# A change to a kernel

A Trainium2 kernel in raw Bass. Each change is traced through the code before it is run; then its result is given, and at the end why.

## The inputs

From the reference program:

~~~python
D_MODEL = 2048
BATCH = 1
SEQ = 256
DEPTH = 1
DEC_BATCH = 1
DEC_SEQ = 64
PAST_LEN = 256
CHUNK = 64
N_HEADS = 8
QK_NOPE = 128
ROPE_DIM = 64
V_DIM = 128
Q_LORA = 512
KV_LORA = 512
ATTN_W = N_HEADS * V_DIM
CONV_CH = D_MODEL - ATTN_W
D_MIX = ATTN_W + CONV_CH
CONV_W = 3
D_IN = Q_LORA + KV_LORA + ROPE_DIM + 3 * CONV_CH
IN_SPLITS = (Q_LORA, Q_LORA + KV_LORA, Q_LORA + KV_LORA + ROPE_DIM,
             Q_LORA + KV_LORA + ROPE_DIM + CONV_CH, Q_LORA + KV_LORA + ROPE_DIM + 2 * CONV_CH)
N_GROUPS = 4
EXPERTS_PER_GROUP = 8
N_EXPERTS = N_GROUPS * EXPERTS_PER_GROUP
TOP_K = 2
D_FF_EXPERT = 512
MOE_BLOCK = 128
QBLK = 128
ROPE_THETA = 10000.0
EPS = 1e-6
ATTN_SCALE = (QK_NOPE + ROPE_DIM) ** -0.5
kernel_name = 'hymba_mla_shortconv_hiermoe_stream_step'
~~~

The reference program's inputs, by name, type and shape:

~~~text
x_prompt: float32 [1, 256, 2048]
x_sample: float32 [1, 64, 2048]
cache_kv_latent: float32 [1, 1, 256, 512]
cache_k_rope: float32 [1, 1, 256, 64]
state_conv: float32 [1, 1, 2, 1024]
norm_mix: float32 [1, 2048]
w_in: float32 [1, 2048, 4160]
norm_q: float32 [1, 512]
w_uq: float32 [1, 512, 1536]
norm_kv: float32 [1, 512]
w_uk: float32 [1, 512, 8, 128]
w_uv: float32 [1, 512, 8, 128]
conv_w: float32 [1, 3, 1024]
norm_attn_out: float32 [1, 1024]
norm_conv_out: float32 [1, 1024]
w_o: float32 [1, 2048, 2048]
norm_ffn: float32 [1, 2048]
w_router_group: float32 [1, 2048, 4]
b_router_group: float32 [1, 4]
w_router_expert: float32 [1, 2048, 4, 8]
b_router_expert: float32 [1, 4, 8]
w_gate: float32 [1, 32, 2048, 512]
w_up: float32 [1, 32, 2048, 512]
w_down: float32 [1, 32, 512, 2048]
norm_final: float32 [2048]
~~~

## The kernel

This version passes the check below. Parts that the changes do not touch are left out, as marked.

~~~python
from contextlib import ExitStack
import concourse.bass as bass
from concourse import mybir
F32 = mybir.dt.float32
F32R = mybir.dt.float32r
I32 = mybir.dt.int32
U32 = mybir.dt.uint32
ALU = mybir.AluOpType
ACT = mybir.ActivationFunctionType
AX = mybir.AxisListType.X
P = 128
D = 2048
SEQ, DEC, PAST = 256, 64, 256
T = SEQ + DEC
TILES = ((0, 128), (128, 128), (256, 64))
CHUNK = 64
H = 8
NOPE, ROPE, VD = 128, 64, 128
QKD = NOPE + ROPE
QL, KL = 512, 512
CH = 1024
NCH = CH // P
KC = D // P
LC = QL // P
KEYS = T + PAST
G, EPG = 4, 8
NE = G * EPG
# ... lines 28 to 32 left out
SLOTS = 6
SLOT = 4096
# ... lines 35 to 40 left out
C_ALL = C_SIN + T
P_MIX, P_Q, P_KV, P_CONV, P_AO, P_CO, P_ST = 0, 16, 20, 24, 48, 56, 64
P_ALL = 80
W_CQ, W_KV, W_KR, W_CONV, W_UV, W_PAIR, W_O = 0, 2, 4, 5, 17, 18, 22
# ... lines 45 to 51 stand in the diff
    p += [("kr", W_KR, 0, ROPE)]
    for j in range(NCH // 2):
        p += [(f"{name}{2 * j + i}", W_CONV + 3 * j + k, P * i, P) for k, name in enumerate("ChB") for i in range(2)]
    return p
KT = ((0, 128), (128, 128), (256, 128), (384, 128), (512, 64))
def psum_jobs():
    jobs = [("par", "act")]
    jobs += [(f"xt{i}_{k}", "dve") for k in range(4) for i in range(3)]
    jobs += [(f"cq{m}", "act") for m in range(LC)] + [(f"ckv{m}", "act") for m in range(LC)]
    jobs += [("kr", "act"), ("cc0", "act"), ("cc1", "act"), ("ckr", "act"), ("krdup", "dve"), ("krrot", "dve")]
    for j in range(NCH // 2):
# ... lines 63 to 69 left out
    def pair_jobs(p):
        return ([(f"qr{p}", "act")] + [(f"q{2 * p + i}", "act") for i in range(2)]
                + [(f"K{2 * p}_0", "dve"), (f"qrot{p}", "dve"), (f"K{2 * p}_1", "dve")]
                + [(f"K{2 * p + 1}_{s}", "dve") for s in range(2)])
    jobs += pair_jobs(0)
    for p in range(H // 2):
        jobs += [(f"S{2 * p + i}{s}", "act") for i in range(2) for s in "ab"]
        if p + 1 < H // 2:
# ... lines 78 to 80 left out
    for n in range(4):
        jobs += [(f"wo{n}_{i}", "dve") for i in range(3)]
# ... lines 83 to 86 left out
def trunk_layer_kernel(nc: bass.Bass, a):
# ... lines 88 to 90 left out
    for name, engine in jobs:
        drain_count[name] = 1 + sum(1 for n, e in jobs[:job_index[name]] if e == engine)
    splits = projections()
    split_index = {name: u for u, (name, _, _, _) in enumerate(splits)}
    with ExitStack() as ctx:
        def sb(name, shape, dt=F32):
            return ctx.enter_context(nc.sbuf_tensor(name, shape, dt))
        def sem(name):
            return ctx.enter_context(nc.semaphore(name))
        ring_at = -(-nc.sbuf_base // 32) * 32
        ring = sb("ring", [P, SLOTS, SLOT])
        assert nc.sbuf_base == ring_at + 4 * SLOTS * SLOT
        hreg = sb("hreg", [P, 3 * D])
        r2 = sb("r2", [P, 3 * D])
        assert nc.sbuf_base == ring_at + 4 * (SLOTS * SLOT + 6 * D)
        parts_at = ring_at + 4 * SPLIT_SLOTS * SLOT
        hreg_at = ring_at + 4 * SLOTS * SLOT
        w_hi = nc.alloc_sbuf_tensor_at("w_hi", [P, 2, KC, P], F32R, offset=parts_at)
        w_lo = nc.alloc_sbuf_tensor_at("w_lo", [P, 2, KC, P], F32R, offset=parts_at + 4 * 2 * KC * P)
# ... lines 110 to 128 stand in the diff
        sq_q = mix[:, 0:4, :]
        sq_kv = mix[:, 4:8, :]
        cstage = work[:, 0:2 * KL].rearrange("p (i l) -> p i l", i=2)
        ckrstage = work[:, 1024:1280].rearrange("p (i r) -> p i r", i=2)
        csb = work[:, 0:2 * T].rearrange("p (i t) -> p i t", i=2)
        UE = T + 4
        uext = work[:, 640:640 + NCH * UE].rearrange("p (c u) -> p c u", c=NCH)
        cv = work[:, 3232:3232 + UE - 2]
# ... lines 137 to 143 stand in the diff
        xss, xsd, xrs = small[:, 32:35], small[:, 35:38], small[:, 38:41]
        okv = mflat[:, 0:3 * KL].rearrange("p (i l) -> p i l", i=3)
        okr = mflat[:, 1536:1536 + 3 * ROPE].rearrange("p (i r) -> p i r", i=3)
        oul = hreg[0:32, 5120:5120 + P]
# ... lines 148 to 160 left out
        xn = r2[:, :].rearrange("p (i c q) -> p i c q", i=3, c=KC)
        wr = cq[:, :, :].rearrange("p c t -> p (c t)")[:, 0:KC * 36].rearrange("p (c e) -> p c e", c=KC)
        brow = cq[:, :, :].rearrange("p c t -> p (c t)")[:, 576:612]
        gain = ckv[:, :, :].rearrange("p c t -> p (c t)")[:, 0:D]
# ... lines 165 to 189 left out
        cmp = work[:, w0 + 576:w0 + 576 + NE * (MAXB - 1)].rearrange("p (e j) -> p e j", e=NE)
        w0 += 576 + NE * (MAXB - 1)
        extra, xincl, xexcl = (work[:, w0 + NE * k:w0 + NE * k + NE] for k in range(3))
        w0 += 3 * NE
        i8 = sb("i8", [P, 2, 3, 8], U32)
        assert w0 <= 2560, w0
# ... lines 196 to 202 left out
        xx = mflat[:, 4160:4672].rearrange("p (c j s) -> p c j s", c=4, j=4)
# ... lines 204 to 207 left out
        pick = work[:, 3328:3712].rearrange("p (i s) -> p i s", i=3)
        pickr = work[:, 3712:4096].rearrange("p (i s) -> p i s", i=3)
        gpick = work[:, 4096:4480].rearrange("p (i s) -> p i s", i=3)
        eqx = work[:, 4480:4672].rearrange("p (i k s) -> p i k s", i=3, k=2)
# ... lines 212 to 217 stand in the diff
        psum_full = sem("psum_full")
        drained = {"act": sem("drained_act"), "dve": sem("drained_dve")}
        s_ones = sem("s_ones")
        xT_hi_ready, xT_lo_ready = sem("xT_hi_ready"), sem("xT_lo_ready")
        w_hi_ready, w_lo_ready = sem("w_hi_ready"), sem("w_lo_ready")
        x_squared, x_rooted, x_scaled = sem("x_squared"), sem("x_rooted"), sem("x_scaled")
        ssq_full, rooted, normed = sem("ssq_full"), sem("rooted"), sem("normed")
        kr_ready, conv_squared, heads_summed = sem("kr_ready"), sem("conv_squared"), sem("heads_summed")
        sq_summed, pool_step = sem("sq_summed"), sem("pool_step")
        ulast_ready = sem("ulast_ready")
        q_ready, max_ready, p_ready = sem("q_ready"), sem("max_ready"), sem("p_ready")
        wo_half_used = sem("wo_half_used")
        s_xagain, s_router, s_gffn, s_gfin = sem("s_xagain"), sem("s_router"), sem("s_gffn"), sem("s_gfin")
        hg_ready, h_squared, logits_full = sem("hg_ready"), sem("h_squared"), sem("logits_full")
        hot_ready, route_in, route_act, route_pe = sem("hot_ready"), sem("route_in"), sem("route_act"), sem("route_pe")
        routed = sem("routed")
        dve_step = sem("dve_step")
        conv_summed = sem("conv_summed")
        gates_ready, x_gates = sem("gates_ready"), sem("x_gates")
        pick_ready, gathered, g_copied, transposed = sem("pick_ready"), sem("gathered"), sem("g_copied"), sem("transposed")
        xg_ready, weights_used, h_copied, folded = sem("xg_ready"), sem("weights_used"), sem("h_copied"), sem("folded")
        silu_ready, hT_ready, y_copied = sem("silu_ready"), sem("hT_ready"), sem("y_copied")
# ... lines 240 to 246 stand in the diff
        s_out, s_stage, s_final = sem("s_out"), sem("s_stage"), sem("s_final")
        xp, xs = a["x_prompt"][0], a["x_sample"][0]
        x_src = (xp[0:128, :], xp[128:256, :], xs)
        w_in = a["w_in"][0].rearrange("(c p) n -> p c n", p=P)
# ... lines 251 to 256 left out
        def full(name):
            return job_index[name] + 1
        def claim(pe, name):
            n = job_index[name] - RB
            if n >= 0:
                before, engine = jobs[n]
                pe.wait_ge(drained[engine], drain_count[before])
            return bank(name)
        def slot_count(n):
            return 32 * sum(1 for k in range(n + 1) if slot_of_item(k) == slot_of_item(n))
        def expert_count(s):
            return 32 * (1 + sum(1 for k in range(W_END) if slot_of_item(k) == s))
        def wslot(n):
            return ring[:, slot_of_item(n), :]
        def w_raw(u, half):
# ... lines 272 to 277 stand in the diff
                return n, [(v[:, k:k + 8, :], w_in[:, k:k + 8, first:first + count]) for k in (0, 8)], last
            for m in range(2):
                yield cols(W_CQ + m, 256 * m, 256, f"cq{2 * m + 1}")
            for m in range(2):
# ... lines 282 to 284 left out
            for j in range(NCH // 2):
                for k, (first, job) in enumerate(((base + CH, "C"), (base + 2 * CH, "h"), (base, "B"))):
                    yield cols(W_CONV + 3 * j + k, first + 256 * j, 256, f"{job}{2 * j + 1}")
            v = wslot(W_UV).rearrange("p (c n) -> p c n", c=LC)
            yield W_UV, [(v[:, k:k + 2, :], w_uv[:, k:k + 2, :]) for k in (0, 2)], "V4_1"
            for p in range(H // 2):
                s = wslot(W_PAIR + p)
                yield W_PAIR + p, [
                    (s[:, 0:1536].rearrange("p (c n) -> p c n", c=LC), w_uq[:, :, 2 * QKD * p:2 * QKD * (p + 1)]),
                    (s[:, 1536:2560].rearrange("p (c n) -> p c n", c=LC), w_uk[:, :, 256 * p:256 * (p + 1)]),
                ], f"K{2 * p + 1}_1"
            for n in range(4):
                for half in range(2):
                    v = wslot(W_O + 2 * n + half).rearrange("p (c n) -> p c n", c=8)
                    k0 = 8 * (1 - half)
                    yield W_O + 2 * n + half, [
                        (v[:, k:k + 4, :], w_o[:, k0 + k:k0 + k + 4, 512 * n:512 * n + 512]) for k in (0, 4)
                    ], (f"half{n}" if half == 0 else f"wo{n}_2")
        w1 = list(phase1_weights())
        assert [n for n, _, _ in w1] == list(range(W_END))
# ... lines 305 to 312 left out
        def late_loads(sp):
            sp.wait_ge(psum_full, full(f"K{H - 1}_1"))
            for i in range(4):
                v = a["w_router_group"][0].rearrange("(i p c) e -> i p c e", p=P, c=4)
                sp.dma_start(wr[:, 4 * i:4 * i + 4, 0:G], v[i]).then_inc(s_router, 16)
                v = a["w_router_expert"][0].rearrange("(i p c) g e -> i p c (g e)", p=P, c=4)
                sp.dma_start(wr[:, 4 * i:4 * i + 4, G:G + NE], v[i]).then_inc(s_router, 16)
            sp.dma_start(brow[:, 0:G], a["b_router_group"].to_broadcast([P, G])).then_inc(s_router, 16)
            sp.dma_start(brow[:, G:G + NE],
                         a["b_router_expert"].rearrange("a g e -> a (g e)").to_broadcast([P, NE])).then_inc(s_router, 16)
            sp.dma_start(gain, a["norm_ffn"].to_broadcast([P, D])).then_inc(s_gffn, 16)
            sp.wait_ge(psum_full, full(f"PV{H - 1}"))
            sp.wait_ge(s_stage, 64)
            sp.wait_ge(ssq_full, 4)
            for i, (t0, tn) in enumerate(TILES):
                sp.dma_start(xtile[0:tn, i, :], x_src[i]).then_inc(s_xagain, 16)
        used_by = {n: last for n, _, last in w1}
        item_before = {}
        holder = {s: None for s in range(SLOTS)}
        for n in range(W_END):
            item_before[n] = holder[slot_of_item(n)]
            holder[slot_of_item(n)] = n
        def wait_slot_free(sp, last):
            if last in split_index:
                sp.wait_ge(w_lo_ready, 2 * split_index[last] + 2)
            elif last.startswith("half"):
                sp.wait_ge(wo_half_used, int(last[4:]) + 1)
            else:
                sp.wait_ge(psum_full, full(last))
        block = ctx.enter_context(nc.Block())
        @block.sync
        def _(sp):
            sp.dma_start(xtile[:, 0, :], x_src[0]).then_inc(s_x[0], 16)
            sp.dma_start(xtile[:, 1, :], x_src[1]).then_inc(s_x[1], 16)
            sp.dma_start(xtile[0:64, 2, :], x_src[2]).then_inc(s_x[2], 16)
            sp.dma_start(const[:, :], a["const"]).then_inc(s_const, 16)
# ... lines 349 to 370 stand in the diff
            for i, (t0, tn) in enumerate(TILES):
                sp.wait_ge(fin_ready, i + 1)
                out = a["y_prompt"][0][t0:t0 + tn, :] if i < 2 else a["y_sample"][0]
                sp.dma_start(out, xtile[0:tn, i, :]).then_inc(s_final, 16)
            sp.wait_ge(s_final, 48)
            sp.wait_ge(s_out, 64)
            sp.wait_ge(s_stage, 64)
        @block.gpsimd
        def _(pool):
# ... lines 380 to 389 left out
            for which, (squares, last) in enumerate(((sq_q, "cq3"), (sq_kv, "ckv3"))):
                pool.wait_ge(drained["act"], drain_count[last])
                for m in range(1, LC):
                    ins = pool.tensor_tensor(squares[:, 0, :], squares[:, 0, :], squares[:, m, :], ALU.add)
                    if m < LC - 1:
# ... lines 395 to 413 left out
            running_sum(acc_conv, NCH, lambda c: pool.wait_ge(conv_squared, c + 1), conv_summed)
# ... lines 415 to 420 left out
            running_sum(acc_att, H, lambda h: pool.wait_ge(drained["act"], drain_count[f"PV{h}"]), heads_summed)
            pool.wait_ge(hg_ready, 12)
            pool.dma_start(gain, a["norm_final"].rearrange("(a d) -> a d", a=1).to_broadcast([P, D])).then_inc(s_gfin, 16)
        @block.tensor
        def _(pe):
            def wait_weights(n):
                pe.wait_ge(slot_full[slot_of_item(n)], slot_count(n))
# ... lines 428 to 440 left out
            def project(name):
# ... lines 442 to 444 left out
                for c in range(KC):
# ... lines 446 to 449 left out
                    hi, lo = w_hi[:, u % 2, c, 0:width], w_lo[:, u % 2, c, 0:width]
# ... lines 451 to 479 left out
            for j in range(NCH // 2):
# ... lines 481 to 485 left out
                if j == 0:
                    pe.wait_ge(normed, 2 * LC)
# ... lines 488 to 497 left out
            wait_weights(W_UV)
# ... lines 499 to 511 left out
            def queries_and_keys(p):
                wait_weights(W_PAIR + p)
# ... lines 514 to 535 left out
            def scores(h):
# ... lines 537 to 539 left out
                pe.wait_ge(drained["dve"], drain_count[f"K{h}_1"])
# ... lines 541 to 571 left out
            pe.wait_ge(normed, 2 * LC)
# ... lines 573 to 575 left out
            for p in range(H // 2):
                scores(2 * p)
                scores(2 * p + 1)
                if p + 1 < H // 2:
# ... lines 580 to 583 left out
                    attend(h)
            def output(n):
                b = [claim(pe, f"wo{n}_{i}") for i in range(3)]
                for half in range(2):
# ... lines 588 to 606 stand in the diff
                                                 start=half == 0 and j == 1, stop=final)
                            if final:
                                last.then_inc(psum_full, 1)
                            elif j == 7:
# ... lines 611 to 666 left out
            def gate_up(x, s):
                w = ring[:, s, :].rearrange("p (m c n) -> p m c n", m=2, c=4)
                for c in (0, 2):
                    for m in range(2):
                        for o in range(2):
                            r = B * (2 * m + o)
                            last = pe.matmul(ps[r:r + B, 2, :], x[:, c + o, s, :], w[:, m, c + o, :],
                                             start=s == 0 and c == 0, stop=s == 3 and c == 2)
                return last
# ... lines 676 to 679 left out
            def down(s):
                w = ring[:, s, :].rearrange("p (c n) -> p c n", c=2)
                for c in range(2):
                    for j in range(4):
                        last = pe.matmul(ps[B * j:B * (j + 1), 4, :], hT[:, 2 * (s - 4) + c, :], w[:, c, 512 * j:512 * j + 512],
                                         start=s == 4 and c == 0, stop=s == 5 and c == 1)
                return last
            def combine(gates, rows, full_sem, free_sem, value):
                for u in range(12):
# ... lines 689 to 692 left out
                    pe.matmul(ps[0:tn, 5 + u % 3, :], gates[:, t0:t0 + tn], rows[n], start=True, stop=True).then_inc(full_sem, 1)
            def extra_blocks(q, comb_before, e):
                count = pe.value_load(tables[0:1, 1, bass.ds(e, 1)], min_val=1, max_val=MAXB)
                with pe.If(count > 1):
                    before = pe.value_load(tables[0:1, 0, bass.ds(e, 1)], min_val=0, max_val=64)
                    with pe.Fori(1, count) as k:
                        x = before + k
                        pe.wait_ge(x_pick, x)
                        pe.wait_ge(gt_copied, q + 1)
                        gather(pickrx, slice(0, B), x_gathered)
                        pe.wait_ge(x_copied, x)
                        pe.wait_ge(xg_ready, e + 2)
                        gathered_T(x_transposed)
                        pe.wait_ge(x_gates, x)
# ... lines 707 to 725 stand in the diff
            gathered_T(transposed)
            pe.wait_ge(routed, 3)
            with pe.Fori(0, NE // 4) as q:
                comb_before = q * 12 + 1
                for b in range(4):
                    e = q * 4 + b
                    pe.wait_ge(xg_ready, e + 1)
                    for s in range(4):
                        pe.wait_ge(slot_full[s], e * 32 + expert_count(s))
                        gate_up(xg, s).then_inc(weights_used, 1)
                    if b == 3:
                        pe.wait_ge(pick_ready, q + 2)
                    cols = slice(B * ((b + 1) % 4), B * ((b + 1) % 4) + B)
# ... lines 739 to 749 left out
                    for s in (4, 5):
                        pe.wait_ge(slot_full[s], e * 32 + expert_count(s))
                        if s == 4 and b:
                            pe.wait_ge(y_copied, e)
                        down(s).then_inc(weights_used, 1)
# ... lines 755 to 757 left out
                drained_extra = pe.value_load(tables[0:1, 2, bass.ds(q * 4 + 3, 1)], min_val=12, max_val=12 * 64)
# ... lines 759 to 761 left out
        def _(act):
# ... lines 763 to 766 left out
            for first, src, n in loads:
                act.dma_start(par_rows[first:first + n, :], src.rearrange("a (c p) -> (a c) p", p=P)).then_inc(s_par, 16)
            act.wait_ge(s_ones, 2)
            act.activation(small[:, 63:64], eps_col, ACT.Sqrt)
            for i, (t0, tn) in enumerate(TILES):
# ... lines 772 to 774 left out
                act.activation(xsd[0:tn, i:i + 1], xss[0:tn, i:i + 1], ACT.Sqrt, bias=eps_col[0:tn, :], scale=1.0 / D).then_inc(x_rooted, 1)
            act.wait_ge(psum_full, full("par"))
            drain("par", act.copy(par[:, :], bank("par")[:, 0:P_ALL]))
            def split_hi(u):
# ... lines 779 to 781 left out
                act.wait_ge(slot_full[slot_of_item(n)], slot_count(n))
                if u >= 2:
                    act.wait_ge(psum_full, full(splits[u - 2][0]))
                for half in range(2):
                    act.copy(w_hi[:, u % 2, 8 * half:8 * half + 8, 0:width], w_raw(u, half)).then_inc(w_hi_ready, 1)
            for k in range(4):
                for i, (t0, tn) in enumerate(TILES):
                    act.wait_ge(drained["dve"], drain_count[f"xt{i}_{k}"])
                    act.copy(xT_hi[:, 4 * k:4 * k + 4, t0:t0 + tn], xT_raw[:, (3 * k + i) % 2, :, 0:tn]).then_inc(xT_hi_ready, 1)
# ... lines 791 to 794 left out
            def latent(name, dst, sqd):
                for m in range(LC):
# ... lines 797 to 800 left out
                    act.wait_ge(psum_full, full(f"{name}{m}"))
# ... lines 802 to 806 left out
            act.wait_ge(psum_full, full("kr"))
            drain("kr", act.copy(kraw, bank("kr")[0:ROPE, 0:T]))
            for i in range(2):
                act.wait_ge(psum_full, full(f"cc{i}"))
                drain("cc", act.copy(ckv[:, :, T + P * i:T + P * (i + 1)], bank(f"cc{i}").rearrange("p (c k) -> p c k", c=LC)))
            act.wait_ge(psum_full, full("ckr"))
            drain("ckr", act.copy(krt[:, T:T + 256], bank("ckr")[:, 0:256]))
            def conv_square(c):
# ... lines 815 to 817 left out
                act.activation(sq[:, c % 2, :], mix[:, 8 + c, :], ACT.Square).then_inc(conv_squared, 1)
            for j in range(NCH // 2):
                for i in range(2):
                    split_hi(split_index[f"C{2 * j + i}"] + 2)
                    act.wait_ge(psum_full, full(f"C{2 * j + i}"))
                    if j:
                        act.wait_ge(drained["dve"], drain_count[f"h{2 * (j - 1) + i}"])
                    drain("C", act.copy(csb[:, i, :], bank(f"C{2 * j + i}")[:, 0:T]))
                    if j == i == 0:
                        act.wait_ge(ssq_full, 2)
                        act.wait_ge(normed, LC)
# ... lines 829 to 834 left out
                if j == 0:
                    for i, (t0, tn) in enumerate(TILES):
                        act.wait_ge(psum_full, full(f"okv{i}"))
                        drain("okv", act.copy(okv[0:tn, i, :], bank(f"okv{i}")[0:tn, :]))
                    act.wait_ge(psum_full, full("okr"))
                    act.copy(okr[:, 0:2, :], bank("okr")[:, 0:2 * ROPE].rearrange("p (i r) -> p i r", i=2))
                    drain("okr", act.copy(okr[0:64, 2, :], bank("okr")[0:64, 2 * ROPE:3 * ROPE]))
            for k, (k0, kn) in enumerate(KT):
                for v in range(2):
                    act.wait_ge(psum_full, full(f"V{k}_{v}"))
                    drain("V", act.copy(vals[0:kn, k, 512 * v:512 * v + 512], bank(f"V{k}_{v}")[0:kn, :]))
# ... lines 846 to 849 left out
            act.wait_ge(normed, 2 * LC)
            root_of("conv", ps[:, SSQ_BANK, 0:T], CH)
            act.wait_ge(psum_full, full("ulast"))
            drain("ulast", act.copy(oul, bank("ulast")[0:32, 0:P]))
            def queries(p):
                act.wait_ge(psum_full, full(f"qr{p}"))
                if p:
                    act.wait_ge(q_ready, p)
                drain("qr", act.copy(qraw, bank(f"qr{p}")[:, 0:T]))
                for i in range(2):
                    act.wait_ge(psum_full, full(f"q{2 * p + i}"))
                    drain("q", act.copy(qt[:, p % 2, i, :], bank(f"q{2 * p + i}")[:, 0:T]))
            def exps(h):
# ... lines 863 to 865 left out
                if h >= 2:
                    act.wait_ge(psum_full, full(f"PT{h - 2}b"))
# ... lines 868 to 875 left out
            def head_out(h):
                if h == 0:
                    act.wait_ge(s_out, 64)
                act.wait_ge(psum_full, full(f"PV{h}"))
                b = bank(f"PV{h}")
                act.copy(mix[:, h, :], b[:, 0:T])
# ... lines 882 to 898 stand in the diff
                    if n or i:
                        act.wait_ge(h_squared, 3 * n + i)
                    act.activation(junk[0:tn, :], xtile[0:tn, i, 512 * n:512 * n + 512], ACT.Square,
                                   accum_out=hss[0:tn, i, n:n + 1]).then_inc(h_squared, 1)
            def router_copies(n):
                for i, (t0, tn) in enumerate(TILES):
                    act.wait_ge(psum_full, full(f"rt{n}_{i}"))
                    u = 3 * n + i
# ... lines 907 to 916 stand in the diff
            act.activation(hsd, hsum, ACT.Sqrt, bias=eps_col[:, :], scale=1.0 / D).then_inc(route_act, 1)
            act.wait_ge(route_in, 2)
            act.activation(gx, gx, ACT.Exp).then_inc(route_act, 1)
            act.wait_ge(route_in, 3)
            act.activation(ev, dv, ACT.Exp).then_inc(route_act, 1)
            def copy_gathered(src_full, value, signal):
                act.wait_ge(src_full, value)
                act.copy(gsb, ps[:, 0, :]).then_inc(signal, 1)
            def copy_xT(dst, src_full, value, signal):
                act.wait_ge(src_full, value)
                act.copy(dst.rearrange("p c j s -> p (c j s)"), ps[:, 1, :]).then_inc(signal, 1)
            def copy_gate_up(signal):
                act.copy(hsb.rearrange("p c q -> p q c"), ps[:, 2, :].rearrange("p (q c) -> p q c", c=4)).then_inc(signal, 1)
            def silu(signal):
                act.activation(sil, ps[:, 3, 0:256].rearrange("p (c m s) -> p c m s", c=4, m=2)[:, :, 0, :], ACT.Silu).then_inc(signal, 1)
            def copy_result(rows, signal):
                for j in range(4):
                    last = act.copy(rows[j], ps[B * j:B * (j + 1), 4, :])
                last.then_inc(signal, 1)
            def extra_blocks(e):
                count = act.value_load(tables[0:1, 1, bass.ds(e, 1)], min_val=1, max_val=MAXB)
                with act.If(count > 1):
                    before = act.value_load(tables[0:1, 0, bass.ds(e, 1)], min_val=0, max_val=64)
                    with act.Fori(1, count) as k:
                        x = before + k
                        copy_gathered(x_gathered, x, x_copied)
                        copy_xT(xx, x_transposed, x, x_ready)
# ... lines 944 to 954 stand in the diff
            act.wait_ge(routed, 3)
            with act.Fori(0, NE // 4) as q:
                for b in range(4):
# ... lines 958 to 964 left out
                    if b == 0:
                        act.wait_ge(gt_full, q + 1)
                        act.wait_ge(comb_added, q * 12 + 1)
                        act.copy(gT, ps[:, 0, 0:T]).then_inc(gt_copied, 1)
# ... lines 969 to 971 left out
            used = act.value_load(tables[0:1, 2, NE - 1:NE], min_val=12, max_val=12 * 64)
            act.wait_ge(x_added, used)
            for i, (t0, tn) in enumerate(TILES):
                act.wait_ge(comb_added, 12 * (NE // 4 - 1) + 4 * (i + 1) + 1)
                act.activation(r2[0:tn, D * i:D * (i + 1)], xtile[0:tn, i, :], ACT.Square, accum_out=xss[0:tn, i:i + 1]).then_inc(fin_squared, 1)
                act.wait_ge(fin_squared, i + 1)
                act.activation(xsd[0:tn, i:i + 1], xss[0:tn, i:i + 1], ACT.Sqrt, bias=eps_col[0:tn, :], scale=1.0 / D).then_inc(fin_rooted, 1)
        @block.vector
        def _(dve):
# ... lines 981 to 994 left out
            def xT_low(v):
# ... lines 996 to 998 left out
                dve.tensor_tensor(xT_lo[:, 4 * k:4 * k + 4, t0:t0 + tn], xT_raw[:, v % 2, :, 0:tn],
                                  xT_hi[:, 4 * k:4 * k + 4, t0:t0 + tn].bitcast(F32), ALU.subtract).then_inc(xT_lo_ready, 1)
            def xT_jobs(first, end):
                for v in range(first, end):
# ... lines 1003 to 1006 left out
                    dve.wait_ge(psum_full, full(f"xt{i}_{k}"))
# ... lines 1008 to 1012 left out
            def split_lo(u):
# ... lines 1014 to 1016 left out
                for half in range(2):
                    dve.wait_ge(w_hi_ready, 2 * u + half + 1)
                    f = slice(8 * half, 8 * half + 8)
                    dve.tensor_tensor(w_lo[:, u % 2, f, 0:width], w_raw(u, half), w_hi[:, u % 2, f, 0:width].bitcast(F32),
                                      ALU.subtract).then_inc(w_lo_ready, 1)
# ... lines 1022 to 1031 left out
            def scale_chunks(which, chunks, gains):
                dve.wait_ge(rooted, which)
                link(dve.reciprocal(rs, rs))
                for m, dst in enumerate(chunks):
                    dve.scalar_tensor_tensor(dst, dst, par[:, gains + m:gains + m + 1], rs, ALU.mult, ALU.mult).then_inc(normed, 1)
            def rotate(out, plain, swapped, a_, b_, name):
                if name == "krrot":
                    dve.wait_ge(psum_full, full("krdup"))
# ... lines 1040 to 1042 left out
                dve.wait_ge(psum_full, full(name))
# ... lines 1044 to 1049 left out
            rotate(krt[:, 0:T], bank("krdup")[:, 0:T], bank("krrot")[:, 0:T], rot_a, rot_b, "krrot").then_inc(kr_ready, 1)
# ... lines 1051 to 1056 left out
            def conv_input(c):
                dve.wait_ge(psum_full, full(f"h{c}"))
# ... lines 1059 to 1061 left out
                drain("h", dve.tensor_tensor(uext[:, c, SEQ + 4:UE], b[:, SEQ:T], csb[:, c % 2, SEQ:T], ALU.mult))
                dve.wait_ge(drained["dve"], drain_count[f"h{c}"])
            def conv(c):
                tap = [par[:, P_CONV + NCH * j + c:P_CONV + NCH * j + c + 1] for j in range(3)]
                link(dve.tensor_scalar(cv, uext[:, c, 2:UE], tap[2], None, ALU.mult))
                for j in (1, 0):
                    link(dve.scalar_tensor_tensor(cv, uext[:, c, j:j + UE - 2], tap[j], cv, ALU.mult, ALU.add))
                dve.wait_ge(psum_full, full(f"B{c}"))
                b = bank(f"B{c}")
                link(dve.tensor_tensor(mix[:, 8 + c, 0:SEQ], b[:, 0:SEQ], cv[:, 0:SEQ], ALU.mult))
                drain("B", dve.tensor_tensor(mix[:, 8 + c, SEQ:T], b[:, SEQ:T], cv[:, SEQ + 2:UE - 2], ALU.mult))
                dve.wait_ge(drained["dve"], drain_count[f"B{c}"])
            for j in range(NCH // 2):
# ... lines 1075 to 1083 left out
            link(dve.tensor_copy(ulast[:, 0:2, :], uext[:, :, SEQ:SEQ + 2].rearrange("p c k -> p k c")))
# ... lines 1085 to 1091 left out
            scale_chunks(3, [mix[:, 8 + c, :] for c in range(NCH)], P_CO)
            def keys(p):
                for i in range(2):
                    for s, (k0, kn) in enumerate(((0, 256), (256, 320))):
                        name = f"K{2 * p + i}_{s}"
                        dve.wait_ge(psum_full, full(name))
                        drain(name, dve.tensor_copy(kt[:, p % 2, i, k0:k0 + kn], bank(name)[:, 0:kn]))
# ... lines 1099 to 1104 stand in the diff
                dve.wait_ge(psum_full, full(f"S{h}b"))
                for out, src in ((mx[i][0:64, 0:1], a_[0:64, 0:64]), (mx[i][64:128, 0:1], a_[64:128, 0:128]),
                                 (mx[i][0:64, 1:2], a_[0:64, 128:320]), (mx[i][64:128, 1:2], a_[64:128, 128:384])):
# ... lines 1108 to 1117 left out
            def probs_T(h):
                pt = ptb[h % 2]
                dve.wait_ge(psum_full, full(f"PT{h}a"))
                drain("PTa", dve.tensor_copy(pt[:, 0:384], bank(f"PT{h}a")[:, 0:384]))
                dve.wait_ge(psum_full, full(f"PT{h}b"))
                dve.tensor_copy(pt[:, 384:512], bank(f"PT{h}b")[:, 0:128])
                drain("PTb", dve.tensor_copy(pt[0:64, 512:576], bank(f"PT{h}b")[0:64, 128:192]))
            keys(0)
            for p in range(H // 2):
                for h in (2 * p, 2 * p + 1):
# ... lines 1128 to 1144 stand in the diff
                    h, b = xtile[0:tn, i, f], bank(name)
                    if i < 2:
                        drain(name, dve.tensor_tensor(h, b, h, ALU.add))
                    else:
                        link(dve.tensor_tensor(h, b[0:64, :], h, ALU.add))
                        drain(name, dve.tensor_tensor(h, b[64:128, :], h, ALU.add))
# ... lines 1151 to 1155 left out
            dve.tensor_reduce(hsum, hss, AX, ALU.add).then_inc(route_in, 1)
# ... lines 1157 to 1160 left out
            for i, (t0, tn) in enumerate(TILES):
                b = ps[0:tn, ACC_BANK, 36 * i:36 * i + 36]
                for dst, c0, cn in ((lg, 0, G), (le, G, NE)):
                    last = dve.scalar_tensor_tensor(dst[0:tn, i, 0:cn], b[:, c0:c0 + cn], hrs[0:tn, i:i + 1],
                                                    brow[0:tn, c0:c0 + cn], ALU.mult, ALU.add)
# ... lines 1166 to 1172 left out
            dve.tensor_tensor(gx, lg[:, :, 0:G], m8[:, :, 0:1].to_broadcast([P, 3, G]), ALU.subtract).then_inc(route_in, 1)
# ... lines 1174 to 1187 left out
            dve.tensor_tensor(dv, v8[:, :, 1], v8[:, :, 0], ALU.subtract).then_inc(route_in, 1)
# ... lines 1189 to 1192 left out
            dve.tensor_tensor(hot2, hot[:, :, 0, :], hot[:, :, 1, :], ALU.add).then_inc(hot_ready, 1)
# ... lines 1194 to 1210 left out
            def pick_tokens(link, where, width, eq, pick, pickr, gpick, signal, gates_signal):
# ... lines 1212 to 1216 left out
                dve.tensor_tensor(gpick, eq[:, :, 0, :], eq[:, :, 1, :], ALU.add).then_inc(gates_signal, 1)
            def add_results(full_sem, value, signal):
                for u in range(12):
# ... lines 1220 to 1223 left out
                    dve.tensor_tensor(h, ps[0:tn, 5 + u % 3, :], h, ALU.add).then_inc(signal, 1)
# ... lines 1225 to 1228 left out
            def extra_blocks(e):
                count = dve.value_load(tables[0:1, 1, bass.ds(e, 1)], min_val=1, max_val=MAXB)
                with dve.If(count > 1):
                    before = dve.value_load(tables[0:1, 0, bass.ds(e, 1)], min_val=0, max_val=64)
                    with dve.Fori(1, count) as k:
                        x = before + k
# ... lines 1235 to 1239 left out
                        link_x(dve.tensor_scalar(dest, dest, float(-B), None, ALU.add))
                        pick_tokens(link_x, dest, B, eqx, pickx, pickrx, gpickx, x_pick, x_gates)
                        assert done[0] == x_links
                        dve.wait_ge(x_silu, x)
                        times_up(x_hT)
                        add_results(x_full, lambda v: before * 12 + (k * 12 + v - 12), x_added)
            pick_tokens(link, place, P, eq, pick, pickr, gpick, pick_ready, gates_ready)
            dve.wait_ge(route_pe, 2)
            link(dve.tensor_tensor(cmp, ps[:, ACC_BANK, 0:NE].unsqueeze(2).to_broadcast([P, NE, MAXB - 1]),
                                   const[:, C_THR:C_THR + MAXB - 1].unsqueeze(1).to_broadcast([P, NE, MAXB - 1]), ALU.is_gt))
            link(dve.tensor_reduce(extra, cmp, AX, ALU.add))
            link(dve.tensor_tensor_scan(xincl, extra, extra, 0.0, ALU.add, ALU.bypass))
            link(dve.tensor_tensor(xexcl, xincl, extra, ALU.subtract))
# ... lines 1253 to 1258 stand in the diff
            dve.sem_inc(x_step, x_links)
            links = 12
            dve.wait_ge(routed, 3)
            with dve.Fori(0, NE // 4) as q:
# ... lines 1263 to 1267 left out
                for b in range(4):
                    e = q * 4 + b
                    link_q(dve.tensor_copy(dest, placex))
                    link_q(dve.tensor_scalar(placex, placex, -512.0, None, ALU.add))
                    if b == 3:
                        dve.wait_ge(gathered, q * 4 + 4)
                        dve.wait_ge(gt_full, q + 1)
                        link_q(dve.tensor_scalar(place, place, float(-P), None, ALU.add))
# ... lines 1276 to 1279 left out
                assert done[0] == links, done
# ... lines 1281 to 1287 left out
def shape_constants():
# ... lines 1289 to 1291 left out
    half = ROPE // 2
# ... lines 1293 to 1333 left out
~~~

## The check

Each version is built for the chip and then run in the instruction-level simulator with its race detector on. The run must end, and the outputs must be finite and agree with the reference within bounds. A version can fail by a data race, a semaphore race, a deadlock, NaN or inf, wrong values, a read of memory that it has not written, or a refusal by the build. The simulator fills memory that was never written with NaN and refuses most reads of bytes that still belong to an earlier tile.

## Change 1, to the kernel above

~~~diff
--- before.py
+++ after.py
@@ -45,7 +45,7 @@
 W_END = 30
 SPLIT_SLOTS = 4
 def slot_of_item(n):
-    return n % SPLIT_SLOTS if n < W_PAIR else n % SLOTS
+    return n % SPLIT_SLOTS if n < W_UV else (n - W_UV + 1) % (SPLIT_SLOTS - 1)
 def projections():
     p = [(f"cq{m}", W_CQ + m // 2, P * (m % 2), P) for m in range(LC)]
     p += [(f"ckv{m}", W_KV + m // 2, P * (m % 2), P) for m in range(LC)]
@@ -110,19 +110,25 @@
         xT_lo = nc.alloc_sbuf_tensor_at("xT_lo", [P, KC, T], F32R, offset=hreg_at)
         xT_hi = nc.alloc_sbuf_tensor_at("xT_hi", [P, KC, T], F32R, offset=hreg_at + 4 * 3 * D)
         mix = sb("mix", [P, KC, T])
+        assert nc.sbuf_base == ring_at + 4 * (SLOTS * SLOT + 6 * D + KC * T)
         ckv = sb("ckv", [P, LC, KEYS])
         cq = sb("cq", [P, LC, T])
         krt = sb("krt", [P, KEYS])
         const = sb("const", [P, C_ALL])
         par = sb("par", [P, P_ALL])
         ones = sb("ones", [P, P])
-        work = sb("work", [P, 5160])
+        work = sb("work", [P, 4960])
         small = sb("small", [P, 64])
-        tables = sb("tables", [1, 3, NE], I32)
+        tables = sb("tables", [1, 4, NE], I32)
         ps = ctx.enter_context(nc.psum_tensor("ps", [P, 8, 512], F32))
         ident = const[:, C_ID:C_ID + P]
         cos, sin = const[:, C_COS:C_COS + T], const[:, C_SIN:C_SIN + T]
         xtile = hreg[:, :].rearrange("p (i d) -> p i d", i=3)
+        mix_at = hreg_at + 4 * 6 * D
+        o_hi = nc.alloc_sbuf_tensor_at("o_hi", [P, 4, 2, 512], F32R, offset=parts_at)
+        o_lo = nc.alloc_sbuf_tensor_at("o_lo", [P, 4, 2, 512], F32R, offset=parts_at + 4 * SLOT)
+        m_hi = nc.alloc_sbuf_tensor_at("m_hi", [P, KC, SEQ], F32R, offset=parts_at - 4 * SLOT)
+        m_lo = nc.alloc_sbuf_tensor_at("m_lo", [P, KC, T], F32R, offset=mix_at)
         mflat = mix[:, :, :].rearrange("p c t -> p (c t)")
         xnorm = [mflat[:, 0:D], mflat[:, D:2 * D], work[:, 1408:1408 + D]]
         xT_raw = work[:, 3456:4480].rearrange("p (b c t) -> p b c t", b=2, c=4)
@@ -137,7 +143,7 @@
         sq = work[:, 3554:3554 + 2 * T].rearrange("p (i t) -> p i t", i=2)
         rs = work[:, 4194:4194 + T]
         rot_a = work[:, 4514:4514 + T]
-        rot_b = work[:, 4834:4834 + T]
+        rot_b = mix[:, KC - 1, :]
         kraw = cv[0:ROPE, 0:T]
         ulast = small[:, 0:32].rearrange("p (r c) -> p r c", r=4)
         eps_col = small[:, 62:63]
@@ -212,6 +218,8 @@
         pickx = work[:, 4672:4768].rearrange("p (i s) -> p i s", i=3)
         pickrx = work[:, 4768:4864].rearrange("p (i s) -> p i s", i=3)
         gpickx = work[:, 4864:4960].rearrange("p (i s) -> p i s", i=3)
+        m_hi_ready, m_lo_ready = sem("m_hi_ready"), sem("m_lo_ready")
+        o_hi_ready, o_lo_ready, o_used = sem("o_hi_ready"), sem("o_lo_ready"), sem("o_used")
         s_const, s_par, s_par_pool, s_cache = sem("s_const"), sem("s_par"), sem("s_par_pool"), sem("s_cache")
         s_x = [sem(f"s_x{i}") for i in range(3)]
         slot_full = [sem(f"slot_full{i}") for i in range(SLOTS)]
@@ -240,7 +248,7 @@
         gt_full, gt_copied, comb_full, comb_added = sem("gt_full"), sem("gt_copied"), sem("comb_full"), sem("comb_added")
         x_pick, x_gathered, x_copied, x_transposed = sem("x_pick"), sem("x_gathered"), sem("x_copied"), sem("x_transposed")
         x_ready, x_hcopied, x_folded = sem("x_ready"), sem("x_hcopied"), sem("x_folded")
-        x_silu, x_hT, x_ycopied, extra_used = sem("x_silu"), sem("x_hT"), sem("x_ycopied"), sem("extra_used")
+        x_silu, x_hT, x_ycopied, extra_used = sem("x_silu"), sem("x_hT"), sem("x_ycopied"), [sem(f"extra_used{s}") for s in range(SLOTS)]
         x_gtfull, x_gtcopied, x_full, x_added = sem("x_gtfull"), sem("x_gtcopied"), sem("x_full"), sem("x_added")
         blk_step, x_step = sem("blk_step"), sem("x_step")
         fin_squared, fin_rooted, fin_ready = sem("fin_squared"), sem("fin_rooted"), sem("fin_ready")
@@ -272,6 +280,14 @@
             _, n, col, width = splits[u]
             w = wslot(n)[:, 0:KC * (256 if width == P else width)].rearrange("p (c n) -> p c n", c=KC)
             return w[:, 8 * half:8 * half + 8, col:col + width]
+        def o_raw(v):
+            w = wslot(W_O + v // 4).rearrange("p (c n) -> p c n", c=8)
+            return w[:, 2 * (v % 4):2 * (v % 4) + 2, :]
+        def wait_pair_used(engine, v):
+            if v % 8 == 7:
+                engine.wait_ge(psum_full, full(f"wo{v // 8}_1"))
+            else:
+                engine.wait_ge(o_used, v + 1 - v // 8)
         def phase1_weights():
             def cols(n, first, count, last):
                 v = wslot(n)[:, 0:KC * count].rearrange("p (c n) -> p c n", c=KC)
@@ -349,22 +365,20 @@
             for n, parts, _ in w1:
                 if item_before[n] is not None:
                     wait_slot_free(sp, used_by[item_before[n]])
-                elif n >= SPLIT_SLOTS:
-                    sp.wait_ge(psum_full, full(splits[-1][0]))
                 for dst, src in parts:
                     sp.dma_start(dst, src).then_inc(slot_full[slot_of_item(n)], 16)
-                if n == W_O + 5:
+                if n == W_O + 2:
                     late_loads(sp)
             for i in range(SLOTS):
-                wait_slot_free(sp, used_by[holder[i]])
+                wait_slot_free(sp, used_by[holder[i]] if i < SPLIT_SLOTS - 1 else "wo3_2")
                 for dst, src in expert_slot(i, a["w_gate"][0, 0], a["w_up"][0, 0], a["w_down"][0, 0]):
                     sp.dma_start(dst, src).then_inc(slot_full[i], 16)
-            sp.wait_ge(routed, 3)
+            sp.wait_ge(routed, 4)
             with sp.Fori(1, NE) as e:
-                before = sp.value_load(tables[0:1, 0, bass.ds(e, 1)], min_val=0, max_val=64)
+                used = sp.value_load(tables[0:1, 3, bass.ds(e, 1)], min_val=1, max_val=65)
                 for i in range(SLOTS):
                     sp.wait_ge(weights_used, e * SLOTS + (i + 1 - SLOTS))
-                    sp.wait_ge(extra_used, before * SLOTS + (i + 1))
+                    sp.wait_ge(extra_used[i], used)
                     w = [a[k][0, bass.ds(e, 1)].rearrange("a b c -> (a b) c") for k in ("w_gate", "w_up", "w_down")]
                     for dst, src in expert_slot(i, *w):
                         sp.dma_start(dst, src).then_inc(slot_full[i], 16)
@@ -588,19 +602,28 @@
                     wait_weights(W_O + 2 * n + half)
                     w = wslot(W_O + 2 * n + half).rearrange("p (c n) -> p c n", c=8)
                     if n == 0 and half == 0:
-                        pe.wait_ge(normed, 16)
+                        pe.wait_ge(m_lo_ready, NCH)
                     for j in range(8):
                         c = 8 * (1 - half) + j
+                        v = 8 * n + 4 * half + j // 2
                         if n == half == 0 and j == 4:
                             pe.wait_ge(rooted, 3)
                             sum_squares(heads_summed, H, acc_att, SSQ_BANK)
                         if n == 0 and half == 1 and j % 2 == 0:
-                            pe.wait_ge(normed, 16 + j + 2)
+                            pe.wait_ge(m_lo_ready, NCH + j + 2)
+                        if j % 2 == 0:
+                            pe.wait_ge(o_lo_ready, v + 1)
                         first, final = half == 0 and j == 0, half == 1 and j == 7
                         for i in range(2):
-                            last = pe.matmul(b[i], mix[:, c, P * i:P * (i + 1)], w[:, j, :], start=first, stop=final)
+                            rows = slice(P * i, P * (i + 1))
+                            hi, lo = o_hi[:, v % 4, j % 2, :], o_lo[:, v % 4, j % 2, :]
+                            pe.matmul(b[i], m_hi[:, c, rows], hi, start=first, stop=False)
+                            pe.matmul(b[i], m_hi[:, c, rows], lo, start=False, stop=False)
+                            last = pe.matmul(b[i], m_lo[:, c, rows], hi, start=False, stop=final)
                             if final:
                                 last.then_inc(psum_full, 1)
+                        if j % 2 and not final:
+                            last.then_inc(o_used, 1)
                         if j % 2:
                             for k in range(2):
                                 last = pe.matmul(b[2][64 * k:64 * k + 64, :], mix[:, c - 1 + k, 256:320], w[:, j - 1 + k, :],
@@ -707,19 +730,20 @@
                         gates_T(gpickx, B, x_gtfull)
                         pe.wait_ge(x_ready, x)
                         for s in range(4):
-                            gate_up(xx, s).then_inc(extra_used, 1)
+                            gate_up(xx, s).then_inc(extra_used[s], 1)
                         pe.wait_ge(x_hcopied, x)
                         fold(x_folded)
                         pe.wait_ge(x_hT, x)
                         pe.wait_ge(y_copied, e + 1)
                         for s in (4, 5):
-                            down(s).then_inc(extra_used, 1)
+                            down(s).then_inc(extra_used[s], 1)
                         pe.wait_ge(x_ycopied, x)
                         pe.wait_ge(x_gtcopied, x)
                         pe.wait_ge(comb_added, comb_before)
                         pe.wait_ge(x_added, x * 12)
                         combine(gTx, yx, x_full, x_added, lambda v: x * 12 + v)
-            pe.sem_inc(extra_used, SLOTS)
+            for s in range(SLOTS):
+                pe.sem_inc(extra_used[s], 1)
             pe.wait_ge(pick_ready, 1)
             gather(pickr, slice(0, B), gathered)
             pe.wait_ge(g_copied, 1)
@@ -882,17 +906,36 @@
                 if h >= 2:
                     act.wait_ge(heads_summed, h - 1)
                 drain("PV", act.activation(sq[:, h % 2, :], b[:, 0:T], ACT.Square))
+            def mix_hi(c):
+                act.copy(m_hi[:, c, :], mix[:, c, 0:SEQ]).then_inc(m_hi_ready, 1)
+            def w_o_hi(first, end):
+                for v in range(first, end):
+                    act.wait_ge(slot_full[slot_of_item(W_O + v // 4)], slot_count(W_O + v // 4))
+                    if v >= 4:
+                        wait_pair_used(act, v - 4)
+                    act.copy(o_hi[:, v % 4], o_raw(v)).then_inc(o_hi_ready, 1)
             queries(0)
             for p in range(H // 2):
                 exps(2 * p)
                 exps(2 * p + 1)
+                if p == 0:
+                    act.wait_ge(normed, 2 * LC + NCH)
+                mix_hi(NCH + 2 * p)
+                mix_hi(NCH + 2 * p + 1)
                 if p + 1 < H // 2:
                     queries(p + 1)
+                else:
+                    w_o_hi(0, 4)
                 head_out(2 * p)
                 head_out(2 * p + 1)
             act.wait_ge(ssq_full, 4)
             act.wait_ge(normed, 16)
             root_of("attn", ps[:, SSQ_BANK, 0:T], H * VD)
+            for p in range(H // 2):
+                w_o_hi(4 + p, 5 + p)
+                for h in (2 * p, 2 * p + 1):
+                    act.wait_ge(normed, 16 + h + 1)
+                    mix_hi(h)
             def squares(n):
                 for i, (t0, tn) in enumerate(TILES):
                     act.wait_ge(drained["dve"], drain_count[f"wo{n}_{i}"])
@@ -907,10 +950,11 @@
                     if u >= 2:
                         act.wait_ge(logits_full, u - 1)
                     drain("rt", act.copy(rtb[u % 2][:, :, 0:tn], bank(f"rt{n}_{i}")[:, 0:4 * tn].rearrange("p (c t) -> p c t", c=4)))
-            for n in range(4):
-                if n:
-                    squares(n - 1)
-                    router_copies(n - 1)
+            for n in range(1, 4):
+                w_o_hi(8 * n + (3 if n > 1 else 0), 8 * n + 4)
+                squares(n - 1)
+                w_o_hi(8 * n + 4, min(8 * n + 11, 32))
+                router_copies(n - 1)
             squares(3)
             router_copies(3)
             act.wait_ge(route_in, 1)
@@ -944,11 +988,11 @@
                         act.wait_ge(x_gtfull, x)
                         act.wait_ge(x_added, x * 12)
                         act.copy(gTx, ps[0:B, 0, 0:T]).then_inc(x_gtcopied, 1)
-                        act.wait_ge(extra_used, x * SLOTS + 4)
+                        act.wait_ge(extra_used[3], x + 1)
                         copy_gate_up(x_hcopied)
                         act.wait_ge(x_folded, x)
                         silu(x_silu)
-                        act.wait_ge(extra_used, x * SLOTS + 6)
+                        act.wait_ge(extra_used[5], x + 1)
                         copy_result(yx, x_ycopied)
             copy_gathered(gathered, 1, g_copied)
             copy_xT(xg, transposed, 1, xg_ready)
@@ -1099,6 +1143,14 @@
                         if i == s == 0:
                             dve.wait_ge(drained["act"], drain_count[f"qr{p}"])
                             rotate(qt[:, p % 2, 2, :], qraw, bank(f"qrot{p}")[:, 0:T], att_a, att_b, f"qrot{p}").then_inc(q_ready, 1)
+            def mix_low(v):
+                c = (v + NCH) % KC
+                dve.wait_ge(m_hi_ready, v + 1)
+                dve.tensor_tensor(m_lo[:, c, 0:SEQ], mix[:, c, 0:SEQ], m_hi[:, c, :].bitcast(F32), ALU.subtract).then_inc(m_lo_ready, 1)
+            def w_o_low(first, end):
+                for v in range(first, end):
+                    dve.wait_ge(o_hi_ready, v + 1)
+                    dve.tensor_tensor(o_lo[:, v % 4], o_raw(v), o_hi[:, v % 4].bitcast(F32), ALU.subtract).then_inc(o_lo_ready, 1)
             def maxima(h):
                 i = h % 2
                 a_, b_ = bank(f"S{h}a"), bank(f"S{h}b")
@@ -1128,17 +1180,26 @@
                     maxima(h)
                 for h in (2 * p, 2 * p + 1):
                     normalise(h)
+                mix_low(2 * p)
+                mix_low(2 * p + 1)
                 if p + 1 < H // 2:
                     keys(p + 1)
+                else:
+                    w_o_low(0, 4)
                 for h in (2 * p, 2 * p + 1):
                     probs_T(h)
             scale_chunks(4, [mix[:, h, :] for h in range(H)], P_AO)
+            for p in range(H // 2):
+                w_o_low(4 + p, 5 + p)
+                mix_low(NCH + 2 * p)
+                mix_low(NCH + 2 * p + 1)
             dve.wait_ge(psum_full, full(f"PV{H - 1}"))
             link(dve.memset(work[:, 1024:2560], 0.0))
             dve.wait_ge(s_xagain, 48)
             dve.wait_ge(s_gffn, 16)
             for n in range(4):
                 f = slice(512 * n, 512 * n + 512)
+                w_o_low(8 * n + (3 if n else 8), min(8 * n + 11, 32))
                 for i, (t0, tn) in enumerate(TILES):
                     name = f"wo{n}_{i}"
                     dve.wait_ge(psum_full, full(name))
@@ -1253,6 +1314,7 @@
             dve.tensor_copy(tables[0:1, 0, :], xexcl[0:1, :]).then_inc(routed, 1)
             dve.tensor_scalar(tables[0:1, 1, :], extra[0:1, :], 1.0, None, ALU.add).then_inc(routed, 1)
             dve.tensor_scalar(tables[0:1, 2, :], xincl[0:1, :], 12.0, 12.0, ALU.mult, ALU.add).then_inc(routed, 1)
+            dve.tensor_scalar(tables[0:1, 3, :], xexcl[0:1, :], 1.0, None, ALU.add).then_inc(routed, 1)
             link(dve.scalar_tensor_tensor(placex, eid, 512.0, rank, ALU.mult, ALU.add))
             dve.sem_inc(comb_added, 1)
             dve.sem_inc(x_added, 12)
~~~

### Trace

1. Hunks in order.
 - `slot_of_item`: items 17 to 29 cycle over slots 0 to 2.
 - Allocation: `work` 5160 to 4960, `tables` gains row 3, and `o_hi`, `o_lo`, `m_hi`, `m_lo` are overlays.
 - `rot_b` moves into `mix` chunk 15.
 - Five new semaphores appear; `extra_used` becomes a list of six.
 - `o_raw` and `wait_pair_used` are new.
 - SP: one wait dropped, `late_loads` after item 24, expert preload waits altered, fourth `routed`, `used` from row 3.
 - PE: three F32R products for rows 0:256, plus `o_used`.
 - PE and ACT: extra-block increments and waits per slot.
 - ACT: `mix_hi`, `w_o_hi`. DVE: `mix_low`, `w_o_low`, fourth table row.

2. Addresses. A slot is 4096 floats, 16384 bytes. `parts_at` is slot 4, so `o_hi` (4·2·512 = 4096) fills slot 4 and `o_lo` slot 5. `m_hi` (16·256 = 4096) at `parts_at - 4 * SLOT` fills slot 3. `m_lo` lies exactly on `mix`, as the new assert fixes. Space falls: `work` loses 800 bytes and `tables` gains 128.

3. Ring schedule. Items 0 to 16 use n % 4; 16 sits in slot 0. Then 17→1, 18→2, 19→0, 20→1, 21→2, 22→0, 23→1, 24→2, 25→0, 26→1, 27→2, 28→0, 29→1. Predecessors: 17 after 13, 18 after 14, 19 after 16, 20 after 17 (`V4_1`), 21 after 18 (`K1_1`), 22 after 19 (`K3_1`), 23 after `K5_1`, 24 after `K7_1`, 25 after `half0`, 26 after `wo0_2`, 27 after `half1`, 28 after `wo1_2`, 29 after `half2`. Each wait names work using weights already loaded. Slots 4 and 5 never receive an item, so the removed `elif` has nothing left to guard. The final holders of slots 0, 1, 2 are 28, 29, 27; the others wait for `wo3_2`.

4. Could `m_hi` overwrite item 15 in slot 3 while it is being split? ACT waits `normed` ≥ 2·4 + 8 = 16 before the first `mix_hi`. The last eight of those increments come from `scale_chunks(3, ...)`, traced on DVE after the convolution loop that consumed h7. The raw reads have ended. Likewise `o_hi` and `o_lo` replace `w_hi` and `w_lo` only at p = 3, after `psum_full` waits far beyond `B7`.

5. In-place `m_lo`. ACT's `m_hi_ready` order is chunks 8..15, then 0..7; `mix_low(v)` uses c = (v + 8) % 16, the same order. DVE overwrites columns 0:256 only after ACT's read signals. Rows 256:320 stay plain F32 and feed the `b[2]` matmuls. PE waits `m_lo_ready` ≥ 8 for chunks 8 to 15, then 8 + j + 2: at j = 0, 10 covers chunks 0 and 1; at j = 6, 16 covers all.

6. Pair ring. For v = 0..3 ACT waits only for item 22. At v = 4 it waits pair 0: `o_used` ≥ 1. At v = 11 it waits pair 7, the final one, through `psum_full` of `wo0_1`. At v = 12 pair 8 needs 9 − 1 = 8: seven increments from n = 0 plus one, correct. At v = 31 pair 27 needs 28 − 3 = 25: 21 from three full groups plus pairs 24..27, correct. `o_used` rides the last F32R matmul of the pair, and the Trainium skill on the tensor engine says matmuls complete in program order, so all reads of that buffer have ended. DVE's overwrite of `o_lo` waits `o_hi_ready`, which follows ACT's pair wait; PE had waited `o_lo_ready`, so DVE's old read of `o_hi` has ended too.

7. Can the interleaving lock at n = 0? PE j = 0 needs `o_lo_ready` 1, supplied at p = 3 before `head_out` and `probs_T`. At j = 4 it does `sum_squares`, giving `ssq_full` 4, which needs only pairs 0 and 1 before it. ACT then roots, DVE scales, and v = 4..7 alternate with chunk pairs in the same order on both engines. SP's `late_loads` waits `ssq_full` 4 after items 22, 23 and 24 are issued, so neither half of n = 0 lacks weights. DVE's wait for `s_xagain` follows all of v ≤ 7, so it starves nothing PE needs for `wo0`.

8. Later trips. ACT: 8..11, `squares(0)`, 12..18, `router_copies(0)`, 19, `squares(1)`, 20..26, `router_copies(1)`, 27, `squares(2)`, 28..31. DVE: 8..10, drain `wo0`, 11..18, drain `wo1`, 19..26, drain `wo2`, 27..31, drain `wo3`. At v = 18 ACT needs pair 14, inside `wo1`; PE reaches it since DVE supplies 11..15 after draining `wo0`. At v = 19 it needs `wo1_1`, and `squares(1)` needs `wo1` drained, which DVE does after v = 18. No cycle appears. PE's router order (lines 611 to 666) is left out; with router n−1 after output n, as the ACT order suggests, `router_copies(0)` needs nothing beyond v = 18.

9. Raw slot reuse: does `half0` cover ACT's and DVE's reads of item 22? PE waits `o_lo_ready` 4 at j = 6, before the matmul that signals; DVE's read is before that, and ACT's precedes `o_hi_ready`. Covered, and the same holds for `wo0_2`.

10. Operands. F32R tiles are written through F32R outputs by ACT copy and DVE subtract, like `w_hi` and `w_lo`. The output is 512 fp32, one bank. The first matmul per bank has `start=first`; the following ones accumulate, with stop only on the last. hi·hi + hi·lo + lo·hi drops just lo·lo, which is negligible.

11. `rot_b` in chunk 15 is floats 4800 to 5119. `xnorm` reaches 4095, `sq_q` and `sq_kv` chunk 7, `okr` 1727. The shown writer afterwards is `conv(7)`, on the same DVE, later. `work` users shown end at 4960 (`gpickx`) and `rot_a` at 4834. The definition of `att_a`, `att_b` is left out; a slice of it above 4960 or onto `rot_b` cannot be checked.

12. Extra blocks. Each `extra_used[s]` starts at 1 and gains one per extra block. SP for expert e waits `xexcl[e] + 1`: all extra blocks of experts below e. ACT at block x waits x + 1 on slots 3 and 5, the last `gate_up` and the last `down`. SP waits `routed` 4 and reads row 3, written by the fourth instruction; PE, ACT and DVE read rows 0 to 2 after 3. The increments come from DVE in order. Only PE increments each `extra_used`.

13. Weighing: no fault on the printed lines. The riskiest access is the in-place `m_lo` over `mix`, closed by `dve.wait_ge(m_hi_ready, v + 1)` and PE's `m_lo_ready` waits. Residual doubt lies in the hidden `att_b` and the router order. The forecast is that it should pass.

Verdict before the run: it passes the check (chance of passing: 83 in 100).

### Result

The version passed the check.

## Why change 1 passed

A near version deadlocked:

~~~text
DeadlockException: Deadlock detected!
simulate(): machine quiescent with 7 timeline(s) still parked — deadlock:
  Core 0: SP waits for PE, PE waits for SP.
  The program has branches, so an instruction said to be still to come may never run.
  Core 0: SP is stuck at I-142 (DMACopy, kernel.py:369): wo_half_used (Sem141) is 1 and must be >= 2. PE I-2811 (Matmult, kernel.py:629) would add 1, but comes 58 instructions after I-2750, where PE is stuck; 2 more instructions would add to it.
[cut]
~~~

From that version to this one:

~~~diff
--- before.py
+++ after.py
@@ -368,5 +368,5 @@
                 for dst, src in parts:
                     sp.dma_start(dst, src).then_inc(slot_full[slot_of_item(n)], 16)
-                if n == W_O + 5:
+                if n == W_O + 2:
                     late_loads(sp)
             for i in range(SLOTS):
~~~

The easiest place to break is SP's queue around `late_loads`. With the three-slot ring, item 27 (`W_O + 5`) goes into slot 2 after item 24, so its load waits for `half1`: `wo_half_used` ≥ 2. PE raises that at the end of the first half of output 1, which first needs `pe.wait_ge(o_lo_ready, v + 1)` with v = 8. DVE makes pair 8 only after `dve.wait_ge(s_xagain, 48)`, and `s_xagain` is raised by `late_loads`.

With `if n == W_O + 5:` all of `late_loads` sits behind that item 27 wait, and the ring closes: SP, PE, SP, since before output 1 PE also waits for `s_router` ≥ 160, which `late_loads` raises. The message shows SP at a DMACopy with `wo_half_used` at 1, needing 2, and PE 58 instructions short of the increment. The lines shown name only SP and PE, and PE's own wait is cut off; from the code it is the `s_router` wait between outputs 0 and 1, and the link through DVE, `o_lo_ready` ≥ 9 at pair 8, comes later and would hold PE too.

`if n == W_O + 2:` issues the reload after item 24. Its printed waits (`K7_1`, `PV7`, `s_stage`, `ssq_full` 4) need only item 22 on the output side, already issued: `sum_squares` comes at j = 4 of the first half of output 0.

The deciding rule comes from the code: SP executes its waits in order. In the kernel before the change, item 27 used `n % SLOTS`, slot 3, and waited only for `K7_1`; outputs had no DVE split.

On a chip. No chip run of this version is shown, and a pass in the simulator leaves that open.

The trace in hindsight. The forecast was right. Step 7 decided it: `late_loads` follows items 22, 23 and 24, and DVE's `s_xagain` wait follows pairs 0 to 7. Step 3 had already listed item 27 after `half1`, the edge the near version closes, but no step joined it to `s_xagain` and pair 8. Step 8's router order and step 11's `att_b` rested on left-out lines; the pass settles both for the simulator.

To carry over. When a ring shrinks or a consumer gains a producer on another engine, recheck each load queued behind slot-free waits: anything the new producer waits for must be issued before a wait that needs that producer's output.
